# A change to a kernel

A Trainium2 kernel in Tile for eight cores. Each change is traced through the code before it is run; then its result is given, and at the end why.

## The inputs

From the reference program:

~~~python
D_MODEL = 1024
BATCH = 1
SEQ = 1024
DEPTH = 2
D_PLE = 256
N_MIXERS = 2
GDN_HEADS = 8
GDN_DK = 128
GDN_DV = 128
GDN_CONV = 4
GDN_CHUNK = 64
GDN_QK = GDN_HEADS * GDN_DK
GDN_V = GDN_HEADS * GDN_DV
GDN_IN = 2 * GDN_QK + 2 * GDN_V + 2 * GDN_HEADS
FOX_HEADS = 16
FOX_DH = 64
FOX_BLOCK = 128
FOX_W = FOX_HEADS * FOX_DH
FOX_IN = 4 * FOX_W + FOX_HEADS
N_GDN = (DEPTH + 1) // 2
N_FOX = DEPTH // 2
DN_ALPHA = (2 * DEPTH) ** 0.25
DN_BETA = (8 * DEPTH) ** -0.25
LN_EPS = 1e-5
RMS_EPS = 1e-6
kernel_name = 'hybrid_gdn_fox_deepnorm_ple'
F32 = jnp.float32
_drawn_inputs = setup_float32
def setup_float32(seed: int = 0) -> dict:
    key = jax.random.key(0)
    ks = jax.random.split(key, 20)
    nrm = jax.random.normal
    x = nrm(ks[0], (BATCH, SEQ, D_MODEL), F32)
    p = nrm(ks[1], (DEPTH, BATCH, SEQ, D_PLE), F32)
    ln_g = 1.0 + 0.02 * nrm(ks[2], (DEPTH, D_MODEL), F32)
    ln_b = 0.02 * nrm(ks[3], (DEPTH, D_MODEL), F32)
    ple_w_gate = nrm(ks[4], (DEPTH, D_MODEL, D_MODEL), F32) * D_MODEL ** -0.5
    ple_w_proj = nrm(ks[5], (DEPTH, D_PLE, D_MODEL), F32) * D_PLE ** -0.5
    gdn_w_in = nrm(ks[6], (N_GDN, D_MODEL, GDN_IN), F32) * D_MODEL ** -0.5
    gdn_conv_w = nrm(ks[7], (N_GDN, GDN_CONV, 2 * GDN_QK + GDN_V), F32) * GDN_CONV ** -0.5
    gdn_a_log = jnp.log(jax.random.uniform(ks[8], (N_GDN, GDN_HEADS), F32, 1.0, 16.0))
    dt = jnp.exp(jax.random.uniform(ks[9], (N_GDN, GDN_HEADS), F32, np.log(1e-3), np.log(1e-1)))
    gdn_dt_bias = dt + jnp.log(-jnp.expm1(-dt))
    gdn_norm_g = 1.0 + 0.02 * nrm(ks[10], (N_GDN, GDN_DV), F32)
    gdn_w_out = nrm(ks[11], (N_GDN, GDN_V, D_MODEL), F32) * (GDN_V ** -0.5) * DN_BETA
    fox_w_in = nrm(ks[12], (N_FOX, D_MODEL, FOX_IN), F32) * D_MODEL ** -0.5
    fox_b_f = jax.random.uniform(ks[13], (N_FOX, FOX_HEADS), F32, 1.0, 5.0)
    fox_q_norm_g = 1.0 + 0.02 * nrm(ks[14], (N_FOX, FOX_DH), F32)
    fox_k_norm_g = 1.0 + 0.02 * nrm(ks[15], (N_FOX, FOX_DH), F32)
    fox_w_out = nrm(ks[16], (N_FOX, FOX_W, D_MODEL), F32) * (FOX_W ** -0.5) * DN_BETA
    return {'x': x, 'p': p, 'ln_g': ln_g, 'ln_b': ln_b, 'ple_w_gate': ple_w_gate,
            'ple_w_proj': ple_w_proj, 'gdn_w_in': gdn_w_in, 'gdn_conv_w': gdn_conv_w,
            'gdn_a_log': gdn_a_log, 'gdn_dt_bias': gdn_dt_bias, 'gdn_norm_g': gdn_norm_g,
            'gdn_w_out': gdn_w_out, 'fox_w_in': fox_w_in, 'fox_b_f': fox_b_f,
            'fox_q_norm_g': fox_q_norm_g, 'fox_k_norm_g': fox_k_norm_g, 'fox_w_out': fox_w_out}
def setup_float32(seed=0):
    import zlib
    import numpy as np
    out = dict(_drawn_inputs(seed))
    spreads = {}
    factors = {'gdn_norm_g': 8.0, 'fox_q_norm_g': 8.0, 'fox_k_norm_g': 8.0}
    for name, (base, spread) in spreads.items():
        noise = np.random.default_rng([zlib.crc32(name.encode()), seed]).standard_normal(out[name].shape)
        drawn = base * np.exp(spread * noise) if base else spread * noise
        out[name] = __import__('jax').numpy.asarray(drawn.astype(out[name].dtype))
    for name, factor in factors.items():
        out[name] = (out[name] * factor).astype(out[name].dtype)
    return out
def setup_inputs():
    return {k: jnp.asarray(v).astype(jnp.bfloat16) for k, v in setup_float32(0).items()}
~~~

## The kernel

This version passes the check below. Parts that the changes do not touch are left out, as marked.

~~~python
import numpy as np
import ml_dtypes
from concourse import mybir
import concourse.bass as bass
from concourse.replica_groups import get_cc_xor_peer_info
BF = mybir.dt.bfloat16
F32 = mybir.dt.float32
AF = mybir.ActivationFunctionType
OP = mybir.AluOpType
AX = mybir.AxisListType
ALPHA = 4.0 ** 0.25
BIG = 1e30
# ... lines 13 to 37 left out
        for cc in range(8):
# ... lines 39 to 46 left out
def kernel(tc, ins, outs):
    nc = tc.nc
    V, A, P, T, SY = nc.vector, nc.scalar, nc.gpsimd, nc.tensor, nc.sync
# ... lines 50 to 65 left out
    with tc.sbuf_pool(name="main", bufs=1) as mp:
        cb = mp.tile([128, NCB, 128], BF, name="cb")
        ch = mp.tile([128, 8, 64], BF, name="ch")
        cf = mp.tile([128, 2, 128], F32, name="cf")
        ident = cb[:, 0, :]
        triu, ones = cf[:, 0, :], cf[:, 1, :]
        xown = mp.tile([128, 1024], BF, name="xown")
        oT = mp.tile([128, 8, 128], BF, name="oT")
        oR = mp.tile([128, 8, 128], BF, name="oR")
# ... lines 75 to 86 stand in the diff
        x2 = mp.tile([128, 1024], BF, name="x2")
        x2T = mp.tile([128, 8, 128], BF, name="x2T")
        mhalf = mp.tile([128, 16], F32, name="mhalf")
        P.memset(mhalf[:], -0.5)
        mtmp = mp.tile([128, 1], F32, name="mtmp")
        epst = mp.tile([128, 2], F32, name="epst")
        P.memset(epst[:, 0:1], 1e-6)
        P.memset(epst[:, 1:2], 1e-5)
        def rsqa(dst, src, e, scale=1.0):
            A.activation(dst, src, AF.Sqrt, scale=scale, bias=epst[:, e:e + 1])
            V.reciprocal(dst, dst)
        def rsq(dst, src, eps, scale=1.0):
# ... lines 99 to 104 stand in the diff
            xn = wout
            xT = gp.tile([128, 8, 1024], BF, name="xT")
            wz = gp.tile([128, 8, 128], BF, name="wz")
# ... lines 108 to 115 left out
            ngf = gp.tile([128, 1], F32, name="ngf")
            wz0 = gp.tile([128, 256], BF, name="wz0")
            wproj = gp.tile([128, 4, 1024], BF, name="wproj")
# ... lines 119 to 140 left out
            SY.dma_start(out=ch[:].rearrange("p a b -> p (a b)"), in_=ch_d[:, :])
            ldw(2)
            SY.dma_start(out=wz[:], in_=gwv[:, :, bass.ds(pid * 128 + 3072, 128)])
            SY.dma_start(out=ngc[:], in_=ins["gdn_norm_g"].rearrange("o d -> d o"))
            for l in range(2):
                SY.dma_start(out=pown[:, l, :], in_=ins["p"][l, 0][bass.ds(pid * 128, 128), :])
                for k in range(2):
                    SY.dma_start(out=wproj[:, 2 * l + k, :], in_=ins["ple_w_proj"][l][k * 128:(k + 1) * 128, :])
            SY.dma_start(out=xown[:], in_=x[bass.ds(pid * 128, 128), :])
# ... lines 150 to 157 stand in the diff
            for g in range(3):
                V.memset(hT[:, g, 0:3], 0.0)
            qkv = [gp.tile([128, 8, 128], BF, name=n) for n in ("qs", "ks", "vs")]
            ba = gp.tile([128, 8, 2], F32, name="ba")
            A.activation(mtmp[:], mhalf[:, 0:1], AF.Exp)
            def warm0(n, tag):
                w_ = PA(tag, [128, 256])
                for _ in range(n):
                    T.matmul(w_[:], lhsT=wz0[:, 0:128], rhs=wz0[:], start=True, stop=True)
# ... lines 167 to 169 left out
            def xpose(b):
                tp = PA(("x", "r")[b % 2], [128, 8, 128], BF)
# ... lines 172 to 178 left out
            def proj_in(g, b0, nb, tag="pj", after=None):
                n = nb * 128
                hp = PA(tag, [128, n])
                for k in range(8):
                    T.matmul(hp[:], lhsT=wqkv[:, g, k, :], rhs=xT[:, k, b0 * 128:b0 * 128 + n], start=k == 0, stop=k == 7)
                dst = hT[:, g, 3 + b0 * 128:3 + b0 * 128 + n]
                if g == 0:
                    A.copy(dst, hp[:])
                elif after is not None:
                    with tc.issue_after(after):
# ... lines 189 to 195 stand in the diff
                    t0 = (h * 4 + b) * 128
                    for j in range(4):
                        T.matmul(cp[:, b, :], lhsT=hT[:, g, t0 + j:t0 + j + 128], rhs=dg[:, g * 4 + j, :], start=j == 0, stop=j == 3)
                dst = qkv[g][:, h * 4:h * 4 + 4, :]
                if g == 1:
                    with tc.issue_after(ln_i.ins):
                        A.activation(thk[:, h, :], cp[:].rearrange("p a b -> p (a b)"), AF.Tanh, scale=0.5)
                    with tc.issue_after(gs_i.ins):
                        V.scalar_tensor_tensor(out=dst.rearrange("p a b -> p (a b)"), in0=thk[:, h, :], scalar=1.0,
                                               in1=cp[:].rearrange("p a b -> p (a b)"), op0=OP.add, op1=OP.mult)
# ... lines 206 to 212 left out
            tp = PA("t", [128, 12], BF)
# ... lines 214 to 247 left out
            eGd = gp.tile([128, 8], F32, name="eGd")
            beG = gp.tile([128, 8], F32, name="beG")
            glast = gp.tile([128, 8], F32, name="glast")
# ... lines 251 to 257 stand in the diff
            V.tensor_scalar(out=yy[:, :, 1:2], in0=ba[:, :, 1:2], scalar1=dtb[:], scalar2=None, op0=OP.add)
            ay_i = V.scalar_tensor_tensor(out=ay[:], in0=yy[:], scalar=-1.0, in1=yy[:], op0=OP.mult, op1=OP.max)
            proj_in(1, 6, 2, after=ay_i.ins)
            A.activation(nea[:], alog[:], AF.Exp)
            A.activation(ay[:], ay[:], AF.Exp, scale=-1.0)
            ln_i = A.activation(ay[:], ay[:], AF.Ln, bias=1.0)
            V.scalar_tensor_tensor(out=yy[:], in0=yy[:], scalar=0.0, in1=ay[:], op0=OP.max, op1=OP.add)
            V.tensor_scalar(out=go[:].unsqueeze(2), in0=yy[:, :, 1:2], scalar1=nea[:], scalar2=-1.0, op0=OP.mult, op1=OP.mult)
            V.tensor_scalar(out=lbt[:].unsqueeze(2), in0=yy[:, :, 0:1], scalar1=-1.0, scalar2=None, op0=OP.mult)
            gps = PA("t", [128, 2, 8])
# ... lines 268 to 288 left out
            def decay(which):
                mi = (2, 1)[which]
                for h in range(2):
# ... lines 292 to 295 left out
                    for b in range(4):
# ... lines 297 to 299 left out
                        else:
                            last = A.activation(DT[:, c, :], gr[:, b, :], AF.Exp, bias=nGc[:, c:c + 1])
                return last if which else None
            decay(0)
            last_exp = decay(1)
# ... lines 305 to 315 left out
            szg = gp.tile([128, 8, 128], BF, name="szg")
            V.tensor_copy(ngf[:], ngc[:])
            pk = []
            def sumsq(h):
                c0 = h * 4
                cs = slice(c0, c0 + 4)
# ... lines 322 to 325 left out
            def prep(h):
                c0 = h * 4
                cs = slice(c0, c0 + 4)
# ... lines 329 to 334 left out
                kk = PA(("x", "r")[h], [128, 4, 128])
# ... lines 336 to 340 left out
            def prep_q(h):
                c0 = h * 4
                cs = slice(c0, c0 + 4)
# ... lines 344 to 368 left out
            def invert(g, lev):
                s = 1 << lev
                c0 = g * 4
                cs = slice(c0, c0 + 4)
                xp = PA("x", [128, 4, 64])
# ... lines 374 to 382 left out
                if lev < 6:
                    X = Xs[lev - 1]
# ... lines 385 to 392 left out
                if lev < 6:
                    tp = PA("t", [128, 4, 64])
# ... lines 395 to 403 left out
            def mats(g):
                c0 = g * 2
                cs = slice(c0, c0 + 2)
                zp = PA("x", [128, 2, 256])
# ... lines 408 to 416 left out
            oss = gp.tile([128, 8], F32, name="oss")
            ob = gp.tile([128, 8, 128], BF, name="ob")
            osq = gp.tile([128, 2, 128], BF, name="osq")
            def chain(c):
                sp = PA("t", [128, 128])
# ... lines 422 to 424 left out
                if c == 0:
                    V.tensor_copy(Sb[1][:], sp[:])
                else:
                    V.scalar_tensor_tensor(out=Sb[c + 1][:], in0=Sb[c][:], scalar=eG[:, c, 0:1], in1=sp[:], op0=OP.mult, op1=OP.add)
            def outs_(cl, tag, tag2):
                n = len(cl)
                op_ = PA(tag, [128, n, 128])
                for b, c in enumerate(cl):
                    T.matmul(op_[:, b, :], lhsT=kda[:, c, 1, :], rhs=uw[:, c, 0, :], start=True, stop=c == 0)
                    if c > 0:
                        T.matmul(op_[:, b, :], lhsT=AQ[:, c, 1, :], rhs=Sb[c][:], start=False, stop=True)
# ... lines 436 to 448 stand in the diff
            lb_i = prep(1)
            for lev in range(7):
# ... lines 451 to 462 left out
            with tc.issue_after(lb_i.ins):
                for c in range(8):
                    V.tensor_scalar(out=dgl[:, c, :], in0=ident, scalar1=eG[:, c, 1:2], scalar2=None, op0=OP.mult)
# ... lines 466 to 469 left out
            mats(2)
            chain(4)
# ... lines 472 to 491 stand in the diff
                    T.transpose(tp[:, 2 * l + k, :], pown[:, l, k * 128:(k + 1) * 128], ident)
            A.copy(pT[:], tp[:])
# ... lines 494 to 516 stand in the diff
        SY.dma_start(out=fwqk[:, :, 2048:2064], in_=fwd[:, :, 4096:4112])
        for k in range(8):
            SY.dma_start(out=fwv[:, k, :], in_=fwd[:, k, 2048:3072])
        with tc.collective(replica_groups=GROUPS, shared_outs=[oR[:]], sems=1) as cc:
# ... lines 521 to 568 stand in the diff
            gc = fp.tile([128, 2], BF, name="gc")
            gcol = fp.tile([128, 1], F32, name="gcol")
# ... lines 571 to 595 stand in the diff
                    SY.dma_start(out=gc[hh * 64:(hh + 1) * 64, 1:2], in_=ins["fox_k_norm_g"].rearrange("o d -> d o"))
# ... lines 597 to 608 stand in the diff
                vr = fp.tile([128, 8, 130], BF, name="vrecv")
                zsnd = fp.tile([128, 8, 128], BF, name="zsnd")
                zr = fp.tile([128, 8, 128], BF, name="zr")
                qkT = fp.tile([128, 8, 2, 128], BF, name="qkT")
                P.memset(vs_[:], 1.0)
                def proj(w, c0, n):
                    p_ = PB("pj", [128, n])
                    for k in range(8):
                        T.matmul(p_[:], lhsT=x2T[:, k, :], rhs=w[:, k, c0:c0 + n], start=k == 0, stop=k == 7)
                    return p_
                fy = fp.tile([128, 16], F32, name="fy")
                fa = fp.tile([128, 16], F32, name="fa")
                lfs = fp.tile([128, 8, 2], F32, name="lfs")
                fss = fp.tile([128, 2, 16], F32, name="fss")
                fsq = fp.tile([128, 2, 16, 64], BF, name="fsq")
                fn = fp.tile([128, 2, 16, 64], BF, name="fn")
                lf = fp.tile([128, 2, 8], F32, name="lf")
                pre = fp.tile([128, 2, 8], F32, name="pre")
                nch = fp.tile([128, 16], F32, name="nch")
                auxk = fp.tile([128, 16, 68], BF, name="auxk")
                auxq = fp.tile([128, 16, 68], BF, name="auxq")
                P.memset(pre[:], 0.0)
                for a_ in (auxk, auxq):
# ... lines 632 to 644 stand in the diff
                        for j in range(4):
                            T.transpose(tp[:, j, :], fn[:, qk, hf * 8 + 2 * j:hf * 8 + 2 * j + 2, :].rearrange("p a b -> p (a b)"), ident)
                        if qk == 0:
                            V.tensor_scalar(out=qkT[:, hf * 4:hf * 4 + 4, qk, :], in0=tp[:], scalar1=gcol[:], scalar2=None, op0=OP.mult)
                        else:
                            A.copy(qkT[:, hf * 4:hf * 4 + 4, qk, :], tp[:])
                with tc.collective(replica_groups=GROUPS, shared_outs=[lfr[:], QK[0:64], vr[:], zr[:]], sems=4) as cc:
                    r0, r1, r2, r3 = cc.sems
                    fps = proj(fwqk, 2048, 16)
                    V.tensor_tensor(out=fy[:], in0=fps[:], in1=bfb[:], op=OP.add)
                    A.activation(fa[:], fy[:], AF.Abs)
                    A.activation(fa[:], fa[:], AF.Exp, scale=-1.0)
# ... lines 657 to 673 stand in the diff
                    for h in range(2):
# ... lines 675 to 693 stand in the diff
                        else:
                            V.tensor_copy(vs_[:].rearrange("p j (a d) -> p j a d", a=2)[:, 4:8, :, 0:64], p4)
                    i2 = cc.remote_dma_broadcast_einops(vr[:], vs_[:], remote_sem=r2, rearrange="R P S F -> S P R F")
                    cc.wait_inc(r2, i2, acquire=[vr[:]])
                    for hf in range(2):
                        p_ = proj(fwz, hf * 512, 512)
                        zt = fp.tile([128, 512], F32, name=f"zt{hf}")
                        A.activation(zt[:], p_[:], AF.Tanh, scale=0.5)
                        with tc.issue_after(cc_i.ins):
                            V.tensor_scalar(out=zt[:], in0=zt[:], scalar1=0.5, scalar2=0.5, op0=OP.mult, op1=OP.add)
# ... lines 704 to 715 stand in the diff
            mneg = fp.tile([128, 16, 2], F32, name="mneg")
            ob2 = fp.tile([128, 8, 128], BF, name="ob2")
            units = [[(0, 7)], [(1, 7)], [(0, 6), (0, 0)], [(1, 6), (1, 0)], [(0, 5), (0, 1)], [(1, 5), (1, 1)],
                     [(0, 4), (0, 2)], [(1, 4), (1, 2)], [(0, 3), (1, 3)]]
            with tc.sbuf_pool(name="att", bufs=6) as ap, tc.psum_pool(name="psC", bufs=1, reuse_waits="tile") as pc:
                def PC(tag, shape, bufs, dt=F32):
                    return pc.tile(shape, dt, tag=tag, name="pc_" + tag, bufs=bufs)
                def pass1(u):
# ... lines 724 to 730 stand in the diff
                                runs[-1][4] += 1
                            else:
                                runs.append([h, tb, sb, i, 1])
                        for h, tb, s0, i0, m in runs:
                            last = s0 + m == tb + 1
                            T.matmul(sp[:, i0:i0 + m, :], lhsT=QK[:, h, tb, 0, :], rhs=QK[:, h, s0:s0 + m, 1, :], start=True, stop=not last)
                            if last:
                                T.matmul(sp[:, i0 + m - 1, :], lhsT=ident, rhs=cb[:, 3, :], start=False, stop=True)
                        for h, tb, s0, i0, m in runs:
                            hb = h * 8 + tb
                            src = sp[:, i0:i0 + m, :].rearrange("p a b -> p (a b)")
                            if tb >= 4:
                                V.tensor_reduce(out=mneg[:, hb, s0 // 4:s0 // 4 + 1], in_=src, axis=AX.X, op=OP.max, negate=True)
                                if s0:
# ... lines 745 to 751 stand in the diff
                        A.copy(QK[64:68, h, tb, 0, :], tq[64:68, i, :])
                def pass2(u):
                    flat = [(i, h, tb, sb) for i, (h, tb) in enumerate(units[u]) for sb in range(tb + 1)]
                    po = PC("po", [128, 2, 65], 2)
                    pts = []
                    for bk in range(2):
                        sp = PC("s2", [128, 4, 128], 2)
                        for j, (i, h, tb, sb) in enumerate(flat[bk * 4:bk * 4 + 4]):
                            T.matmul(sp[:, j, :], lhsT=QK[:, h, sb, 1, :], rhs=QK[:, h, tb, 0, :], start=True, stop=sb != tb)
                            if sb == tb:
                                T.matmul(sp[:, j, :], lhsT=ident, rhs=cb[:, 1, :], start=False, stop=True)
                        pt = ap.tile([128, 4, 128], BF, name="pt")
                        A.activation(pt[:], sp[:], AF.Exp)
                        pts.append(pt)
                    for n, (i, h, tb, sb) in enumerate(flat):
                        T.matmul(po[:, i, :], lhsT=pts[n // 4][:, n % 4, :], rhs=vr[:, sb, h * 65:h * 65 + 65], start=sb == 0, stop=sb == tb)
                    m = len(units[u])
# ... lines 769 to 810 stand in the diff
                        if r:
                            to = get_cc_xor_peer_info(arm.logical, r)
                            for hf in range(2):
                                cc.remote_dma(og[:, r, hs[hf]], x3[:, hs[hf]], remote_sem=cc.sems[hf], pid=to.peer_pid,
                                              routing_id=to.peer_routing_id, dma_engine_mask=to.peer_dma_mask)
                        else:
                            cc.wait_entry_barrier(synchronizes=[og[:]])
                            inc = sum(bin(get_cc_xor_peer_info(arm.logical + q, q).peer_dma_mask).count("1") for q in range(1, 8))
                            for hf in range(2):
                                cc.wait_inc(cc.sems[hf], inc, acquire=[og[:, :, hs[hf]]])
# ... lines 821 to 823 left out
~~~

## The check

Each version is built for the chip and then run in the instruction-level simulator with its race detector on. The run must end, and the outputs must be finite and agree with the reference within bounds. A version can fail by a data race, a semaphore race, a deadlock, NaN or inf, wrong values, a read of memory that it has not written, or a refusal by the build. The simulator fills memory that was never written with NaN and refuses most reads of bytes that still belong to an earlier tile. Tile gives a tile its slot at its first write; tiles of one tag take their slots in the order in which the code first writes them, while other ready work may be reordered; a deadlock over slots is found when the kernel is built.

## Change 1, to the kernel above

~~~diff
--- before.py
+++ after.py
@@ -75,12 +75,13 @@
         wout = mp.tile([128, 8, 1024], BF, name="wout")
         wgate = mp.tile([128, 8, 1024], BF, name="wgate")
         fwqk = mp.tile([128, 8, 2064], BF, name="fwqk")
-        lng = mp.tile([128, 1024], BF, name="lng")
-        lnb = mp.tile([128, 1024], BF, name="lnb")
+        lng = mp.tile([128, 2, 1024], BF, name="lng")
+        lnb = mp.tile([128, 2, 1024], BF, name="lnb")
+        gbb = mp.tile([128, 32], BF, name="gbb")
+        uwr = mp.tile([2, 1024], BF, name="uwr")
         gbr = mp.tile([32, 128], BF, name="gbr")
         gbc = mp.tile([128, 32], F32, name="gbc")
-        ppj = mp.tile([128, 1024], BF, name="ppj")
-        ppjT = mp.tile([128, 8, 128], BF, name="ppjT")
+        ppj = mp.tile([128, 2, 1024], BF, name="ppj")
         fwv = mp.tile([128, 8, 1024], BF, name="fwv")
         pown = mp.tile([128, 2, 256], BF, name="pown")
         pT = mp.tile([128, 4, 128], BF, name="pT")
@@ -99,6 +100,13 @@
             n = src.shape[1]
             V.tensor_scalar(out=dst, in0=src, scalar1=scale, scalar2=eps, op0=OP.mult, op1=OP.add)
             return P.tensor_tensor(out=dst, in0=dst, in1=mhalf[:, 0:n], op=OP.pow)
+        def ln_rows(l, pst):
+            gv = gbb[:].rearrange("p (l a k) -> p l a k", l=2, a=2)
+            for hf in range(2):
+                up = pst([2, 512])
+                for k in range(8):
+                    T.matmul(up[:], lhsT=gv[:, l, :, k], rhs=wgate[:, k, hf * 512:(hf + 1) * 512], start=k == 0, stop=k == 7)
+                A.copy(uwr[:, hf * 512:(hf + 1) * 512], up[:])
         with tc.sbuf_pool(name="gdn", bufs=1) as gp, tc.psum_pool(name="psA", bufs=2) as pa:
             def PA(tag, shape, dt=F32):
                 return pa.tile(shape, dt, tag=tag, name="pa_" + tag, bufs=2)
@@ -150,8 +158,11 @@
             for l in range(2):
                 SY.dma_start(out=gbr[l * 16:l * 16 + 8, :], in_=ins["ln_g"][l].rearrange("(k p) -> k p", p=128))
                 SY.dma_start(out=gbr[l * 16 + 8:l * 16 + 16, :], in_=ins["ln_b"][l].rearrange("(k p) -> k p", p=128))
-            SY.dma_start(out=lng[:], in_=ins["ln_g"][1].partition_broadcast(128))
-            SY.dma_start(out=lnb[:], in_=ins["ln_b"][1].partition_broadcast(128))
+            for l in range(2):
+                SY.dma_start(out=lng[:, l, :], in_=ins["ln_g"][l].partition_broadcast(128))
+                SY.dma_start(out=lnb[:, l, :], in_=ins["ln_b"][l].partition_broadcast(128))
+            for k in range(8):
+                SY.dma_start(out=wgate[:, k, :], in_=ins["ple_w_gate"][0][k * 128:(k + 1) * 128, :])
             dg = gp.tile([128, 12, 128], BF, name="dg")
             cwT = gp.tile([128, 12], F32, name="cwT")
             hT = gp.tile([128, 3, 1028], BF, name="hT")
@@ -189,7 +200,8 @@
                         V.tensor_copy(dst, hp[:])
                 else:
                     V.tensor_copy(dst, hp[:])
-            thk = gp.tile([128, 2, 512], F32, name="thk")
+            DT = gp.tile([128, 8, 128], F32, name="DT")
+            thk = DT[:].rearrange("p c n -> p (c n)").rearrange("p (h n) -> p h n", h=2)
             def conv(g, h, tag="pj"):
                 cp = PA(tag, [128, 4, 128])
                 for b in range(4):
@@ -251,7 +263,6 @@
             Gs = gp.tile([128, 3, 8], BF, name="Gs")
             Gr = gp.tile([128, 8], F32, name="Gr")
             G24 = gp.tile([24, 128], BF, name="G24")
-            DT = gp.tile([128, 8, 128], F32, name="DT")
             DN = gp.tile([128, 8, 128], F32, name="DN")
             dgl = gp.tile([128, 8, 128], BF, name="dgl")
             V.tensor_scalar(out=yy[:, :, 0:1], in0=ba[:, :, 0:1], scalar1=-1.0, scalar2=None, op0=OP.mult)
@@ -436,13 +447,13 @@
                 cs = slice(cl[0], cl[0] + n)
                 for b, c in enumerate(cl):
                     A.activation(osq[:, b, :], op_[:, b, :], AF.Square, accum_out=oss[:, c:c + 1])
-                rsqa(oss[:, cs], oss[:, cs], 0, 1.0 / 128)
+                rsq(oss[:, cs], oss[:, cs], 1e-6, 1.0 / 128)
                 for b, c in enumerate(cl):
                     V.scalar_tensor_tensor(out=ob[:, c, :], in0=op_[:, b, :], scalar=oss[:, c:c + 1], in1=szg[:, c, :], op0=OP.mult, op1=OP.mult)
                 tp = PA(tag2, [128, n, 128], BF)
                 for b, c in enumerate(cl):
-                    T.transpose(tp[:, b, :], ob[:, c, :], ident)
-                V.tensor_scalar(out=oT[:, cs, :], in0=tp[:], scalar1=ngf[:], scalar2=None, op0=OP.mult)
+                    ti = T.transpose(tp[:, b, :], ob[:, c, :], ident)
+                return ti, V.tensor_scalar(out=oT[:, cs, :], in0=tp[:], scalar1=ngf[:], scalar2=None, op0=OP.mult)
             sumsq(0)
             sumsq(1)
             prep(0)
@@ -472,20 +483,6 @@
             chain(5)
             mats(3)
             chain(6)
-            for h in range(2):
-                zp = PA("pj", [128, 4, 128])
-                for b in range(4):
-                    for k in range(8):
-                        T.matmul(zp[:, b, :], lhsT=xT[:, k, (h * 4 + b) * 128:(h * 4 + b + 1) * 128], rhs=wz[:, k, :], start=k == 0, stop=k == 7)
-                with tc.issue_after(last_exp.ins):
-                    sz = A.activation(szg[:, h * 4:h * 4 + 4, :], zp[:], AF.Silu)
-            with tc.issue_after(sz.ins):
-                A.activation(mtmp[:], epst[:, 0:1], AF.Sqrt)
-            outs_([0, 1], "x", "t")
-            outs_([2, 3], "r", "x")
-            outs_([4, 5], "r", "t")
-            outs_([6], "x", "r")
-            outs_([7], "r", "t")
             tp = PA("pj", [128, 4, 128], BF)
             for l in range(2):
                 for k in range(2):
@@ -494,23 +491,31 @@
             tp = PA("pj", [128, 32], BF)
             T.transpose(tp[:], gbr[:], ident[0:32, 0:32])
             V.tensor_copy(gbc[:], tp[:])
-            for hf in range(2):
-                pj = PA("pj", [128, 4, 128])
-                for m in range(4):
+            V.tensor_copy(gbb[:], tp[:])
+            for h in range(2):
+                zp = PA("pj", [128, 4, 128])
+                for b in range(4):
+                    for k in range(8):
+                        T.matmul(zp[:, b, :], lhsT=xT[:, k, (h * 4 + b) * 128:(h * 4 + b + 1) * 128], rhs=wz[:, k, :], start=k == 0, stop=k == 7)
+                with tc.issue_after(last_exp.ins):
+                    sz = A.activation(szg[:, h * 4:h * 4 + 4, :], zp[:], AF.Silu)
+            for l in range(2):
+                for hf in range(2):
+                    pj = PA("pj", [128, 512])
                     for k in range(2):
-                        T.matmul(pj[:, m, :], lhsT=wproj[:, k, (hf * 4 + m) * 128:(hf * 4 + m + 1) * 128], rhs=pT[:, k, :], start=k == 0, stop=k == 1)
-                A.activation(ppjT[:, hf * 4:hf * 4 + 4, :], pj[:], AF.Copy, scale=0.5)
-            for hf in range(2):
-                pj = PA("pj", [128, 512])
-                for k in range(2):
-                    T.matmul(pj[:], lhsT=pT[:, 2 + k, :], rhs=wproj[:, 2 + k, hf * 512:(hf + 1) * 512], start=k == 0, stop=k == 1)
-                A.activation(ppj[:, hf * 512:(hf + 1) * 512], pj[:], AF.Copy, scale=0.5)
-            with tc.high_priority(offset=-100):
-                warm0(24, "pj")
+                        T.matmul(pj[:], lhsT=pT[:, 2 * l + k, :], rhs=wproj[:, 2 * l + k, hf * 512:(hf + 1) * 512], start=k == 0, stop=k == 1)
+                    hs_ = slice(hf * 512, (hf + 1) * 512)
+                    A.activation(ppj[:, l, hs_], pj[:], AF.Copy, scale=0.5)
+                    P.tensor_tensor(out=lnb[:, l, hs_], in0=lnb[:, l, hs_], in1=ppj[:, l, hs_], op=OP.add)
+            outs_([0, 1], "x", "t")
+            outs_([2, 3], "r", "t")
+            outs_([4, 5], "x", "t")
+            outs_([6], "r", "t")
+            ot_i = outs_([7], "pj", "t")
+            with tc.issue_after(ot_i[0].ins):
+                ln_rows(0, lambda sh: PA("pj", sh))
         for k in range(8):
             SY.dma_start(out=wout[:, k, :], in_=ins["gdn_w_out"][0][k * 128:(k + 1) * 128, :])
-        for k in range(8):
-            SY.dma_start(out=wgate[:, k, :], in_=ins["ple_w_gate"][0][k * 128:(k + 1) * 128, :])
         fwd = ins["fox_w_in"][0].rearrange("(k p) c -> p k c", p=128)
         for k in range(8):
             SY.dma_start(out=fwqk[:, k, 0:2048], in_=fwd[:, k, 0:2048])
@@ -521,48 +526,57 @@
             (r,) = cc.sems
             inc = cc.remote_dma_broadcast_einops(oR[:], oT[:], remote_sem=r, rearrange="R P S F -> S P R F")
             cc.wait_inc(r, inc, acquire=[oR[:]])
-        def warm(PT, n, after=None):
-            def go_():
-                w_ = PT("w", [128, 512])
-                for _ in range(n):
-                    T.matmul(w_[:], lhsT=ident, rhs=lng[:, 0:512], start=True, stop=True)
-            if after is None:
-                go_()
-            else:
-                with tc.issue_after(after):
-                    go_()
-        def tail_ln(l, xres, wp, PT):
-            xp = wp.tile([128, 1024], F32, name="xp")
+        def tail(l, xres, xo, wp, PT, done):
+            xp = wp.tile([128, 1024], BF, name="xp")
             st = wp.tile([128, 2, 6], F32, name="st")
             mv = wp.tile([128, 2], F32, name="mv")
+            ve = wp.tile([128, 1], F32, name="ve")
             rs = wp.tile([128, 1], F32, name="rs")
-            nmr = wp.tile([128, 1], F32, name="nmr")
+            hrs = wp.tile([128, 1], F32, name="hrs")
+            ms = wp.tile([128, 2], BF, name="ms")
+            msT = wp.tile([2, 128], BF, name="msT")
             nn = wp.tile([128, 1024], BF, name="nn")
-            nT = wp.tile([128, 8, 128], BF, name="nT")
+            th = wp.tile([128, 1024], BF, name="th")
+            xT_ = wp.tile([128, 8, 128], BF, name="xT_")
             hs = [slice(0, 512), slice(512, 1024)]
             for hf in range(2):
                 yp = PT("pj", [128, 512])
                 for k in range(8):
-                    mm = T.matmul(yp[:], lhsT=oR[:, k, :], rhs=wout[:, k, hs[hf]], start=k == 0, stop=k == 7)
+                    T.matmul(yp[:], lhsT=oR[:, k, :], rhs=wout[:, k, hs[hf]], start=k == 0, stop=k == 7)
                 V.scalar_tensor_tensor(out=xp[:, hs[hf]], in0=xres[:, hs[hf]], scalar=ALPHA, in1=yp[:], op0=OP.mult, op1=OP.add)
-                V.bn_stats(out=st[:, hf, :], in_=xp[:, hs[hf]])
-            warm(PT, 10, mm.ins)
-            V.bn_aggr(out=mv[:], in_=st[:])
-            rsqa(rs[:], mv[:, 1:2], 1)
-            V.tensor_scalar(out=nn[:, hs[0]], in0=xp[:, hs[0]], scalar1=mv[:, 0:1], scalar2=rs[:], op0=OP.subtract, op1=OP.mult)
-            V.scalar_tensor_tensor(out=nmr[:], in0=mv[:, 0:1], scalar=-1.0, in1=rs[:], op0=OP.mult, op1=OP.mult)
-            A.activation(nn[:, hs[1]], xp[:, hs[1]], AF.Identity, scale=rs[:], bias=nmr[:])
-            for hf in range(2):
                 tp = PT("tp", [128, 4, 128], BF)
                 for k in range(4):
-                    T.transpose(tp[:, k, :], nn[:, hf * 512 + k * 128:hf * 512 + (k + 1) * 128], ident)
+                    T.transpose(tp[:, k, :], xp[:, hf * 512 + k * 128:hf * 512 + (k + 1) * 128], ident)
                 for k in range(4):
                     kk = hf * 4 + k
-                    if hf == 1:
-                        A.activation(nT[:, kk, :], tp[:, k, :], AF.Identity, scale=gbc[:, l * 16 + kk:l * 16 + kk + 1], bias=gbc[:, l * 16 + 8 + kk:l * 16 + 9 + kk])
+                    gcl = gbc[:, l * 16 + kk:l * 16 + kk + 1]
+                    if k < 2:
+                        V.tensor_scalar(out=xT_[:, kk, :], in0=tp[:, k, :], scalar1=gcl, scalar2=None, op0=OP.mult)
                     else:
-                        V.tensor_scalar(out=nT[:, kk, :], in0=tp[:, k, :], scalar1=gbc[:, l * 16 + kk:l * 16 + kk + 1], scalar2=gbc[:, l * 16 + 8 + kk:l * 16 + 9 + kk], op0=OP.mult, op1=OP.add)
-            return nn, nT, hs
+                        A.activation(xT_[:, kk, :], tp[:, k, :], AF.Identity, scale=gcl)
+                V.bn_stats(out=st[:, hf, :], in_=xp[:, hs[hf]])
+            V.bn_aggr(out=mv[:], in_=st[:])
+            V.tensor_scalar(out=ve[:], in0=mv[:, 1:2], scalar1=1e-5, scalar2=None, op0=OP.add)
+            P.tensor_tensor(out=rs[:], in0=ve[:], in1=mhalf[:, 0:1], op=OP.pow)
+            V.tensor_scalar(out=ms[:, 0:1], in0=mv[:, 0:1], scalar1=-1.0, scalar2=None, op0=OP.mult)
+            V.tensor_tensor(out=ms[:, 1:2], in0=ve[:], in1=rs[:], op=OP.mult)
+            V.tensor_scalar(out=hrs[:], in0=rs[:], scalar1=0.5, scalar2=None, op0=OP.mult)
+            tp = PT("tp", [2, 128], BF)
+            T.transpose(tp[:], ms[:], ident)
+            V.tensor_copy(msT[:], tp[:])
+            for hf in range(2):
+                V.tensor_scalar(out=nn[:, hs[hf]], in0=xp[:, hs[hf]], scalar1=mv[:, 0:1], scalar2=rs[:], op0=OP.subtract, op1=OP.mult)
+                V.tensor_tensor(out=nn[:, hs[hf]], in0=nn[:, hs[hf]], in1=lng[:, l, hs[hf]], op=OP.mult)
+                V.tensor_tensor(out=nn[:, hs[hf]], in0=nn[:, hs[hf]], in1=lnb[:, l, hs[hf]], op=OP.add)
+            for hf in range(2):
+                gpz = PT("pj", [128, 512])
+                for k in range(8):
+                    T.matmul(gpz[:], lhsT=xT_[:, k, :], rhs=wgate[:, k, hs[hf]], start=k == 0, stop=False)
+                T.matmul(gpz[:], lhsT=msT[:], rhs=uwr[:, hs[hf]], start=False, stop=True)
+                A.activation(th[:, hs[hf]], gpz[:], AF.Tanh, scale=hrs[:])
+                V.tensor_tensor(out=th[:, hs[hf]], in0=th[:, hs[hf]], in1=ppj[:, l, hs[hf]], op=OP.mult)
+                V.tensor_tensor(out=xo[:, hs[hf]], in0=nn[:, hs[hf]], in1=th[:, hs[hf]], op=OP.add)
+                done(hf)
         with tc.sbuf_pool(name="fox", bufs=1, reuse_waits="tile") as fp:
             fwz = fp.tile([128, 8, 1024], BF, name="fwz")
             bfb = fp.tile([128, 16], BF, name="bfb")
@@ -571,25 +585,18 @@
             QK = fp.tile([128, 2, 8, 2, 128], BF, name="QK")
             with tc.psum_pool(name="psB", bufs=2) as pb:
                 def PB(tag, shape, dt=F32):
-                    return pb.tile(shape, dt, tag=tag, name="pb_" + tag, bufs={"pj": 5, "tp": 2, "w": 1}[tag])
+                    return pb.tile(shape, dt, tag=tag, name="pb_" + tag, bufs={"pj": 6, "tp": 2}[tag])
                 P.memset(QK[64:128], 0.0)
                 with tc.sbuf_pool(name="t0", bufs=1, reuse_waits="tile") as wp:
                     V.tensor_copy(fwz[:, :, 0:1], oR[:, :, 0:1])
                     for k in range(8):
                         SY.dma_start(out=fwz[:, k, :], in_=fwd[:, k, 3072:4096])
-                    nn, nT, hs = tail_ln(0, xown, wp, PB)
-                    npT = wp.tile([128, 8, 128], BF, name="npT")
-                    thT = wp.tile([128, 8, 128], BF, name="thT")
-                    for hf in range(2):
-                        cs = slice(hf * 4, hf * 4 + 4)
-                        V.tensor_tensor(out=npT[:, cs, :], in0=nT[:, cs, :], in1=ppjT[:, cs, :], op=OP.add)
-                        gpz = PB("pj", [128, 4, 128])
-                        for m in range(4):
-                            for k in range(8):
-                                T.matmul(gpz[:, m, :], lhsT=wgate[:, k, (hf * 4 + m) * 128:(hf * 4 + m + 1) * 128], rhs=nT[:, k, :], start=k == 0, stop=k == 7)
-                        A.activation(thT[:, cs, :], gpz[:], AF.Tanh, scale=0.5)
-                        V.tensor_tensor(out=thT[:, cs, :], in0=thT[:, cs, :], in1=ppjT[:, cs, :], op=OP.mult)
-                        V.tensor_tensor(out=x2T[:, cs, :], in0=npT[:, cs, :], in1=thT[:, cs, :], op=OP.add)
+                    def to_x2T(hf):
+                        tp = PB("tp", [128, 4, 128], BF)
+                        for k in range(4):
+                            T.transpose(tp[:, k, :], x2[:, hf * 512 + k * 128:hf * 512 + (k + 1) * 128], ident)
+                        V.tensor_copy(x2T[:, hf * 4:hf * 4 + 4, :], tp[:])
+                    tail(0, xown, x2, wp, PB, to_x2T)
                 SY.dma_start(out=bfb[:], in_=ins["fox_b_f"][0].partition_broadcast(128))
                 for hh in range(2):
                     SY.dma_start(out=gc[hh * 64:(hh + 1) * 64, 0:1], in_=ins["fox_q_norm_g"].rearrange("o d -> d o"))
@@ -597,12 +604,6 @@
                 V.scalar_tensor_tensor(out=gcol[:], in0=gc[:, 0:1], scalar=0.125, in1=gc[:, 1:2], op0=OP.mult, op1=OP.mult)
                 for h in range(2):
                     SY.dma_start(out=QK[64:68, h, :, 0, :], in_=qr_d[:, h * 1024:(h + 1) * 1024].rearrange("a (b c) -> a b c", c=128))
-                def x2_natural():
-                    for hf in range(2):
-                        tp = PB("tp", [128, 4, 128], BF)
-                        for k in range(4):
-                            T.transpose(tp[:, k, :], x2T[:, hf * 4 + k, :], ident)
-                        V.tensor_copy(x2[:, hf * 512:(hf + 1) * 512], tp[:].rearrange("p a b -> p (a b)"))
                 lfsnd = fp.tile([128, 8, 6], BF, name="lfsnd")
                 lfr = fp.tile([128, 8, 6], BF, name="lfr")
                 vs_ = fp.tile([128, 8, 130], BF, name="vsend")
@@ -632,13 +633,14 @@
                     P.memset(a_[:], 0.0)
                 P.memset(auxk[:, :, 64:65], 1.0)
                 P.memset(auxq[:, :, 65:68], 1.0)
-                def qk_proj(qk):
+                def qk_proj(qk, after):
                     for hf in range(2):
                         hs = slice(hf * 8, hf * 8 + 8)
                         p_ = proj(fwqk, qk * 1024 + hf * 512, 512)
                         p3 = p_[:].rearrange("p (h d) -> p h d", d=64)
                         A.activation(fsq[:, qk, hs, :], p3, AF.Square)
-                        V.tensor_reduce(out=fss[:, qk, hs], in_=fsq[:, qk, hs, :], axis=AX.X, op=OP.add)
+                        with tc.issue_after(after.ins):
+                            V.tensor_reduce(out=fss[:, qk, hs], in_=fsq[:, qk, hs, :], axis=AX.X, op=OP.add)
                         rsqa(fss[:, qk, hs], fss[:, qk, hs], 0, 1.0 / 64)
                         V.tensor_tensor(out=fn[:, qk, hs, :], in0=p3, in1=bcl(fss[:, qk, hs], 64), op=OP.mult)
                         tp = PB("tp", [128, 4, 128], BF)
@@ -657,17 +659,12 @@
                     A.activation(fa[:], fa[:], AF.Ln, bias=1.0)
                     V.scalar_tensor_tensor(out=lfs[:].rearrange("p a b -> p (a b)"), in0=fy[:], scalar=0.0, in1=fa[:], op0=OP.min, op1=OP.subtract)
                     for i in range(3):
-                        V.tensor_copy(lfsnd[:, :, 2 * i:2 * i + 2], lfs[:])
+                        lf_i = V.tensor_copy(lfsnd[:, :, 2 * i:2 * i + 2], lfs[:])
                         if i < 2:
                             V.tensor_tensor(out=lfs[:], in0=lfs[:], in1=lfsnd[:, :, 2 * i:2 * i + 2], op=OP.subtract)
                     i0 = cc.remote_dma_broadcast_einops(lfr[:], lfsnd[:], remote_sem=r0, rearrange="R P S F -> S P R F")
                     cc.wait_inc(r0, i0, acquire=[lfr[:]])
-                    qk_proj(0)
-                    qk_proj(1)
-                    i1 = 0
-                    for h in range(2):
-                        i1 += cc.remote_dma_broadcast_einops(QK[0:64, h].rearrange("p b q t -> p b (q t)"), qkT[h * 64:h * 64 + 64].rearrange("p b q t -> p b (q t)"), remote_sem=r1, rearrange="R P S F -> S P R F")
-                    cc.wait_inc(r1, i1, acquire=[QK[0:64]])
+                    qk_proj(0, lf_i)
                     lfv = lf[:].rearrange("p h b -> p b h")
                     V.tensor_tensor(out=lfv, in0=lfr[:, :, 4:6], in1=lfr[:, :, 2:4], op=OP.add)
                     V.tensor_tensor(out=lfv, in0=lfv, in1=lfr[:, :, 0:2], op=OP.add)
@@ -675,19 +672,25 @@
                         V.tensor_tensor_scan(out=pre[:, h, 1:8], data0=ones[:, 0:7], data1=lf[:, h, 0:7], initial=0.0, op0=OP.mult, op1=OP.add)
                     cps = PB("tp", [128, 16])
                     T.matmul(cps[:], lhsT=triu, rhs=lf[:].rearrange("p h b -> p (h b)"), start=True, stop=False)
-                    T.matmul(cps[:], lhsT=ones, rhs=pre[:].rearrange("p h b -> p (h b)"), start=False, stop=True)
+                    cps_i = T.matmul(cps[:], lhsT=ones, rhs=pre[:].rearrange("p h b -> p (h b)"), start=False, stop=True)
                     V.tensor_scalar(out=nch[:], in0=cps[:], scalar1=-1.0, scalar2=None, op0=OP.mult)
                     for i in range(3):
-                        V.tensor_copy(auxk[:, :, 65 + i], nch[:])
+                        ax_i = V.tensor_copy(auxk[:, :, 65 + i], nch[:])
                         if i < 2:
                             V.tensor_tensor(out=nch[:], in0=nch[:], in1=auxk[:, :, 65 + i], op=OP.subtract)
+                    qk_proj(1, ax_i)
+                    i1 = 0
+                    for h in range(2):
+                        i1 += cc.remote_dma_broadcast_einops(QK[0:64, h].rearrange("p b q t -> p b (q t)"), qkT[h * 64:h * 64 + 64].rearrange("p b q t -> p b (q t)"), remote_sem=r1, rearrange="R P S F -> S P R F")
+                    cc.wait_inc(r1, i1, acquire=[QK[0:64]])
                     for h in range(2):
                         tp = PB("tp", [68, 8, 128], BF)
                         for b in range(8):
-                            T.transpose(tp[:, b, :], auxk[:, h * 8 + b, :], ident)
+                            aux_i = T.transpose(tp[:, b, :], auxk[:, h * 8 + b, :], ident)
                         cc_i = V.tensor_copy(QK[64:68, h, :, 1, :], tp[64:68, :, :])
                     for hf in range(2):
-                        p_ = proj(fwv, hf * 512, 512)
+                        with tc.issue_after((cps_i, aux_i)[hf].ins):
+                            p_ = proj(fwv, hf * 512, 512)
                         p4 = p_[:].rearrange("p (j a d) -> p j a d", a=2, d=64)
                         if hf == 0:
                             A.copy(vs_[:].rearrange("p j (a d) -> p j a d", a=2)[:, 0:4, :, 0:64], p4)
@@ -704,12 +707,11 @@
                             V.tensor_tensor(out=zsnd[:, hf * 4:hf * 4 + 4, :].rearrange("p a b -> p (a b)"), in0=zt[:], in1=p_[:], op=OP.mult)
                     i3 = cc.remote_dma_broadcast_einops(zr[:], zsnd[:], remote_sem=r3, rearrange="R P S F -> S P R F")
                     cc.wait_inc(r3, i3, acquire=[zr[:]])
-                x2_natural()
-            V.tensor_copy(wout[:, :, 0:1], zr[:, :, 0:1])
+            V.tensor_copy(wgate[:, :, 0:1], zr[:, :, 0:1])
+            for k in range(8):
+                SY.dma_start(out=wgate[:, k, :], in_=ins["ple_w_gate"][1][k * 128:(k + 1) * 128, :])
             for k in range(8):
                 SY.dma_start(out=wout[:, k, :], in_=ins["fox_w_out"][0][k * 128:(k + 1) * 128, :])
-            for k in range(8):
-                SY.dma_start(out=wgate[:, k, :], in_=ins["ple_w_gate"][1][k * 128:(k + 1) * 128, :])
             og = fp.tile([128, 8, 1024], BF, name="og")
             for hf in range(2):
                 P.memset(og[:, 1:8, hf * 512:(hf + 1) * 512], 0.0)
@@ -724,7 +726,7 @@
                     flat = [(h, tb, sb) for h, tb in units[u] for sb in range(tb + 1)]
                     for bk in range(2):
                         blocks = flat[bk * 4:bk * 4 + 4]
-                        sp = PC("s1", [128, 4, 128], 3)
+                        sp = PC("s1", [128, 4, 128], 2)
                         runs = []
                         for i, (h, tb, sb) in enumerate(blocks):
                             if runs and runs[-1][0] == h and runs[-1][1] == tb:
@@ -745,7 +747,7 @@
                                     V.tensor_tensor(out=auxq[:, hb, 64:65], in0=mneg[:, hb, 0:1], in1=mneg[:, hb, 1:2], op=OP.min)
                             else:
                                 V.tensor_reduce(out=auxq[:, hb, 64:65], in_=src, axis=AX.X, op=OP.max, negate=True)
-                    tq = PC("tq", [68, 2, 128], 1, BF)
+                    tq = PC("tq", [68, 2, 128], 2, BF)
                     for i, (h, tb) in enumerate(units[u]):
                         T.transpose(tq[:, i, :], auxq[:, h * 8 + tb, :], ident)
                     for i, (h, tb) in enumerate(units[u]):
@@ -769,42 +771,36 @@
                     rl = ap.tile([128, 2], F32, name="rl")
                     V.reciprocal(rl[:, 0:m].unsqueeze(2), po[:, 0:m, 64:65])
                     for i, (h, tb) in enumerate(units[u]):
-                        V.scalar_tensor_tensor(out=ob2[:, tb, h * 64:h * 64 + 64], in0=po[:, i, 0:64], scalar=rl[:, i:i + 1], in1=zr[:, tb, h * 64:h * 64 + 64], op0=OP.mult, op1=OP.mult)
+                        last = V.scalar_tensor_tensor(out=ob2[:, tb, h * 64:h * 64 + 64], in0=po[:, i, 0:64], scalar=rl[:, i:i + 1], in1=zr[:, tb, h * 64:h * 64 + 64], op0=OP.mult, op1=OP.mult)
                     if u % 2 == 1 or u == 8:
                         tbs = [tb for _, tb in units[u]] if u < 8 else [3]
-                        tp = PC("tq", [128, 2, 128], 1, BF)
+                        tp = PC("tq", [128, 2, 128], 2, BF)
                         for i, tb in enumerate(tbs):
                             T.transpose(tp[:, i, :], ob2[:, tb, :], ident)
                         for i, tb in enumerate(tbs):
                             A.copy(oT[:, tb, :], tp[:, i, :])
+                    return last
                 U = len(units)
-                for s in range(U + 2):
-                    if s >= 2:
-                        pass2(s - 2)
+                for s in range(U + 3):
+                    last = pass2(s - 3) if s >= 3 else None
+                    if s == U + 1:
+                        ln_rows(1, lambda sh: PC("s1", sh, 2))
                     if s < U:
-                        pass1(s)
+                        if last is None:
+                            pass1(s)
+                        else:
+                            with tc.issue_after(last.ins):
+                                pass1(s)
             with tc.collective(replica_groups=GROUPS, shared_outs=[oR[:]], sems=1) as cc:
                 (r,) = cc.sems
                 inc = cc.remote_dma_broadcast_einops(oR[:], oT[:], remote_sem=r, rearrange="R P S F -> S P R F")
                 cc.wait_inc(r, inc, acquire=[oR[:]])
             with tc.sbuf_pool(name="fin", bufs=1, reuse_waits="tile") as wp, tc.psum_pool(name="psD", bufs=2, reuse_waits="tile") as pd:
                 def PD(tag, shape, dt=F32):
-                    return pd.tile(shape, dt, tag=tag, name="pd_" + tag, bufs=1 if tag == "w" else 2)
+                    return pd.tile(shape, dt, tag=tag, name="pd_" + tag, bufs={"pj": 4, "tp": 2}[tag])
                 x3 = wp.tile([128, 1024], BF, name="x3")
-                warm(PD, 8)
-                nn, nT, hs = tail_ln(1, x2, wp, PD)
-                th = wp.tile([128, 1024], BF, name="th")
-                for hf in range(2):
-                    V.tensor_tensor(out=nn[:, hs[hf]], in0=nn[:, hs[hf]], in1=lng[:, hs[hf]], op=OP.mult)
-                    V.tensor_tensor(out=nn[:, hs[hf]], in0=nn[:, hs[hf]], in1=lnb[:, hs[hf]], op=OP.add)
-                    V.tensor_tensor(out=nn[:, hs[hf]], in0=nn[:, hs[hf]], in1=ppj[:, hs[hf]], op=OP.add)
-                for hf in range(2):
-                    gpz = PD("pj", [128, 512])
-                    for k in range(8):
-                        T.matmul(gpz[:], lhsT=nT[:, k, :], rhs=wgate[:, k, hs[hf]], start=k == 0, stop=k == 7)
-                    A.activation(th[:, hs[hf]], gpz[:], AF.Tanh, scale=0.5)
-                    V.tensor_tensor(out=th[:, hs[hf]], in0=th[:, hs[hf]], in1=ppj[:, hs[hf]], op=OP.mult)
-                    V.tensor_tensor(out=x3[:, hs[hf]], in0=nn[:, hs[hf]], in1=th[:, hs[hf]], op=OP.add)
+                tail(1, x2, x3, wp, PD, lambda hf: None)
+                hs = [slice(0, 512), slice(512, 1024)]
                 with tc.collective(replica_groups=GROUPS, shared_outs=[og[:]], sems=2) as cc:
                     for arm in tc.SwitchCoreId([mybir.EngineType.Pool], n=128):
                         r = arm.logical % 8
~~~

### Trace

1. The diff, hunk by hunk.
 - Main pool: `lng`, `lnb`, `ppj` become `[128, 2, 1024]`; `gbb` and `uwr` are new; `ppjT` goes.
 - `ln_rows(l, pst)` writes `uwr` through two `[2, 512]` PSUM tiles.
 - Both layers of `lng`/`lnb` load early, as does `wgate` layer 0.
 - `thk` becomes a view of `DT`.
 - `outs_` uses `rsq` and returns two instructions.
 - The end of the first phase is reordered on tags x, r, t, pj; `lnb += ppj` on `P`; `ln_rows(0)`.
 - `warm`/`tail_ln` become `tail`, with a rank-2 correction matmul.
 - psB is pj 6, tp 2; x2 is made first, then x2T.
 - `qk_proj(qk, after)`; the `lfr` work moves between the two calls; the V projections get edges.
 - `wgate` reloads before `wout`.
 - psC: s1 goes 3 to 2, tq 1 to 2; skew 3; `ln_rows(1)`; edges on pass1.
 - psD is pj 4, tp 2; the last layer calls `tail`.

2. Space. Main grows by 3 × 2048 (`lng`, `lnb`, `ppj`) + 64 + 2048 − 2048 = 6208 bytes per partition. The first phase drops `thk`, 4096, for a net 2112. The t0 pool loses `npT`, `thT` and half of `xp`, and gains `th`. The full sum cannot be formed because `NCB` and several gdn tiles are left out. The printed tiles of main, fox and att come to roughly 195 KiB or less against the about 208 KiB usable that the Trainium skill gives in "SBUF — State Buffer". No overflow is shown.

3. PSUM banks. psA: x, r, t, pj with two each is 8. psB: 6 + 2 = 8. psC: s1 2, s2 2, po 2, tq 2 = 8. psD: 6. `[2, 512]` F32 is 2048 bytes, one bank. `[128, 512]` F32 is also one. All fit.

4. Is the gate algebra of `tail` right? With v = var + 1e-5 and rs = v^-0.5, `ms` holds (−mean, v·rs = sqrt(v)). `xT_` is g·xp transposed. gpz = (g·xp)W − mean·(gW) + sqrt(v)·(bW). Tanh with scale 0.5·rs gives 0.5·(LN(xp)·W), since rs·sqrt(v) = 1. The result is nn·g + (b + ppj) + th·ppj, with ppj half the projection: LN + projection·sigmoid. Correct, provided `uwr` row 0 is gW and row 1 is bW.

5. Does `gbb` give those rows? `gbr` rows are l*16 + 0..7 from `ln_g`, l*16 + 8..15 from `ln_b`. The transpose puts row index into column. `"p (l a k) -> p l a k"` with l=2, a=2 gives column l*16 + a*8 + k. For l=1, k=7: columns 23 and 31, g and b of block 7. `lhsT=gv[:, l, :, k]` is `[128, 2]`, step 8; `rhs=wgate[:, k, ...]` rows are k*128 + p. Output `[2, 512]`. Closed: row 0 is gW, row 1 bW.

6. Operand legality. `T.transpose(tp[:], ms[:], ident)` takes `[128, 2]` to `[2, 128]` BF; unit step and an even run, so the two-at-a-time write described in "PSUM — Partial Sum Buffer" of the Trainium skill lands each element correctly. `msT` and `uwr` both occupy partitions 0 to 1, so K=2 matches. The group runs `start=k == 0`, `stop=False`, then `start=False, stop=True` on the same 128×512 output, with no other `start=True` in that bank meanwhile. In the lines that the diff adds, `P` operates only on `lnb`, `ppj`, `ve`, `rs`, `mhalf`, `oss`, all SBUF. Every V instruction has at most one PSUM input. Closed.

7. `rsq(oss[:, cs], ..., 1e-6, 1.0 / 128)`: n = 2 or 1, `mhalf` has 16 columns of −0.5. The value is (sum/128 + 1e-6)^−0.5, what Sqrt and reciprocal gave. All eight oss columns are filled by `accum_out` first, over `[0,1],[2,3],[4,5],[6],[7]`. Closed.

8. Does `thk` on `DT` clobber live data? Two halves: `thk[:, h, :]` covers `DT[:, 4h:4h+4, :]`. Tile orders conflicting accesses to one tile in code order, so `DT` exps traced after conv(1, h) wait for the V read of `thk`. That is safe only if both conv(1, h) calls are traced before `decay(1)`. conv(1) names `ln_i` and `gs_i`, so it follows the Ln; its calls are in left-out lines. Nothing printed puts them after `last_exp = decay(1)`. It stays an unseen dependency, not a finding.

9. Early `wgate` load: the only printed alias is `xn = wout`. `wgate` is written by DMA and first read in `ln_rows(0)`; the old second load is removed. Closed on the printed lines.

10. First-phase tags. pj, at the end of the phase: pT tile, gbr tile, zp ×2, projections ×4, `outs_([7], "pj", "t")`, `up` ×2. Each has a reader traced right after its writer (`gbb` and `gbc` both copy one tile), and no reader needs a later pj tile, so the slots come free. The t tiles of `outs_` are read by the `oT` scale. `issue_after(ot_i[0].ins)` binds only the PE instructions of `ln_rows`, behind an earlier PE instruction. No backward edge.

11. `lnb[:, l, hs_] += ppj`: four trips, each slice once, after the broadcast load and the ppj copy. `tail` reads it later. Removing the separate `+ ppj` in the final phase matches; no double count.

12. `tail(0)`. `x2[:, half]` is written, then `done(hf)` transposes its four blocks and fills `x2T`. tp order: two xp tiles, the ms tile, two x2T tiles; each is drained before two successors need the slot. pj takes four of six. `x2` is whole before `tail(1)` reads it; `x2_natural` has no remaining caller. `hs` is redefined before the last collective uses it. Closed.

13. Edges in the second phase. `lf_i` precedes the reduces of `qk_proj(0)`; `ax_i` precedes those of `qk_proj(1)`. `ax_i` needs `cps`, which needs `lfr`. Could cores wait on each other in a ring? Each sends `lfsnd` from `fps` alone, before needing anything received, so r0 completes everywhere. Order of sends and waits stays r0, r1, r2, r3 with the same counts. tp first writes: q two, cps, k two, aux two, each released without later tp tiles. `cps_i` and `aux_i` both precede the V projections in code. No cycle.

14. Reload. The copy from `zr` to `wgate` waits for the readers in `tail(0)`, and the DMAs overwrite that column afterwards. `wout` still waits for `tail(0)` through its tile accesses, being no longer touched by a copy. The two reloads only swap order. Closed.

15. Attention loop, U = 9, s = 0..11. s=0..2: pass1 only. s=3: pass2(0), then pass1(3) behind its last V instruction. s=8: pass2(5), pass1(8). s=10: pass2(7), `ln_rows(1)`. s=11: pass2(8). pass2(s−3) needs auxiliary rows from pass1(s−3), traced earlier, and not pass1(s). Each pass1 writes two s1 tiles drained by V; tq tiles of pass2 come before those of pass1(s) in code and depend on the V work of pass2 calls, not on that of pass1(s). `ln_rows(1)` reads `wgate` layer 1 and rewrites `uwr` after the reads of `tail(0)`; `tail(1)` follows. All nine pass2 run, so `oT` is complete. No deadlock.

16. Values: `xp` is now bf16 before the mean is taken off. Its rounding is about 2^-9 relative on values of a few units, with a small mean, comparable to the rounding of `nn` already present. bn_stats output remains F32. The check's bounds are not printed, but no large error follows.

17. Weighing: no printed line breaks an order, a bank count or the mathematics. The riskiest new access is `thk` over `DT`, ordered by Tile's tracking of one tile if conv(1) precedes `decay(1)`; the calls are unseen. Next come the space total and bf16 `xp`. The riskiest access with a printed close is the `uwr` matmul, closed by `A.copy(uwr[...], up[:])` traced before each `tail`. The forecast is a pass.

Verdict before the run: it passes the check (chance of passing: 83 in 100).

### Result

The version passed the check.

## Why change 1 passed

A near version read memory that it had not written, or went out of bounds:

~~~text
concourse.bass_interp.WorkerFailure: Worker process crashed during simulation: 1 (exit code 1), 2 (exit code 1), 3 (exit code 1), 4 (exit code 1), 5 (exit code 1), 6 (exit code 1), 7 (exit code 1), 8 (exit code 1)
Worker 1 raised RuntimeError: Attempt to read data for sbuf tensor wgate_108 (id: 13) accessed memory that's uninitialized
(The other workers' errors are in this exception's `raised`, and on stderr.)
~~~

From that version to this one:

~~~diff
--- before.py
+++ after.py
@@ -162,4 +162,6 @@
                 SY.dma_start(out=lng[:, l, :], in_=ins["ln_g"][l].partition_broadcast(128))
                 SY.dma_start(out=lnb[:, l, :], in_=ins["ln_b"][l].partition_broadcast(128))
+            for k in range(8):
+                SY.dma_start(out=wgate[:, k, :], in_=ins["ple_w_gate"][0][k * 128:(k + 1) * 128, :])
             dg = gp.tile([128, 12, 128], BF, name="dg")
             cwT = gp.tile([128, 12], F32, name="cwT")
@@ -515,6 +517,4 @@
         for k in range(8):
             SY.dma_start(out=wout[:, k, :], in_=ins["gdn_w_out"][0][k * 128:(k + 1) * 128, :])
-        for k in range(8):
-            SY.dma_start(out=wgate[:, k, :], in_=ins["ple_w_gate"][0][k * 128:(k + 1) * 128, :])
         fwd = ins["fox_w_in"][0].rearrange("(k p) c -> p k c", p=128)
         for k in range(8):
~~~

The place most easily broken was the first read of `wgate`. The change puts `ln_rows(0, lambda sh: PA("pj", sh))` at the end of the first phase, and its matmul uses `rhs=wgate[:, k, hf * 512:(hf + 1) * 512]`. Before the change the first printed reader was the gate product after `tail_ln(0, ...)`, and the layer 0 loads of `wgate` stood after the first phase, beside those of `wout`.

Tile orders a read behind writes that the code has already traced. A load traced after the read cannot feed it. This version traces the eight layer 0 loads right after those of `lng` and `lnb`, so all eight slices `wgate[:, k, :]` are written, and waited for, before `ln_rows(0)` reads them.

The near version differs only in leaving those loads at the old place, after `ln_rows(0)`. Its message says that a read of `wgate_108` "accessed memory that's uninitialized". It names the tensor, not the instruction; the matmul of `ln_rows(0)` is the only printed reader traced before the late load, and the kernel before the change passed with the loads at that place, so no left-out line reads `wgate` ahead of them. The deciding rule, write traced before read, comes from the code's order, Tile's tracking and the message.

On a chip. No chip run of this version is shown, and a pass in the simulator leaves that open.

The trace in hindsight. Step 9 decided it: "first read in `ln_rows(0)`; the old second load is removed" names the line and the reader, though step 17 ranks `thk` and `uwr` as riskier.

Step 2 adds up: "`lng`, `lnb`, `ppj`) + 64 + 2048 − 2048 = 6208". `gbb` is 64 bytes, `uwr` 2048 and the dropped `ppjT` 2048, so the sum is 3 × 2048 + 64 = 6208. The "net 2112" holds for the first phase alone, where the pool that held `thk` is open beside main; main keeps its 6208 while the fox and att pools are open.

Steps 2 and 8 rested on left-out lines. The pass settles space, the order of `thk` and `DT`, and the bf16 `xp` for these inputs in the simulator.

To carry over. When a change adds an earlier reader of a weight tile that is loaded by DMA, check that every slice's load is traced before that reader, not merely somewhere in the kernel.
